# A change to a kernel

A Trainium2 kernel in raw Bass. Each change is traced through the code before it is run; then its result is given, and at the end why.

## The inputs

From the reference program:

~~~python
D_MODEL = 1024
BATCH = 1
SEQ = 256
DEPTH = 2
N_MIXERS = 4
N_HEADS = 8
HEAD_DIM = D_MODEL // N_HEADS
ROPE_THETA = 10000.0
Q_BLOCK = 128
HG_CHUNK = 64
DA_HALF = HEAD_DIM // 2
NSA_GROUPS = 2
NSA_HPG = N_HEADS // NSA_GROUPS
CMP_BLOCK = 32
CMP_STRIDE = 16
SLC_BLOCK = 64
SLC_TOPK = 16
WINDOW = 512
NSA_Q_BLOCK = 64
D_FF = 2816
N_EXPERTS = 8
TOP_K = 2
D_FF_EXPERT = 3584
MOE_BLOCK = 128
LN_EPS = 1e-5
NEG = -1e30
FORCE = 1e9
DEEPNORM_ALPHA = (2 * DEPTH) ** 0.25
DEEPNORM_BETA = (8 * DEPTH) ** -0.25
N_A_LAYERS = DEPTH // 2
N_B_LAYERS = DEPTH - N_A_LAYERS
CONV_WIDTH = 31
N_HEADS_2 = 16
HEAD_DIM_2 = D_MODEL // N_HEADS_2
D_FF_2 = 4 * D_MODEL
D_PLE = 256
EPS = 1e-6
NEG_BIG = -1e30
_drawn_inputs = setup_inputs
def setup_inputs(seed=0):
    out = dict(first_inputs(seed))
    for name, value in second_inputs(seed + 1).items():
        if name != "x":
            out[name + "_2"] = value
    return out
def setup_inputs(seed=0):
    import zlib
    import numpy as np
    out = dict(_drawn_inputs(seed))
    spreads = {}
    factors = {'hg_lb': 8.0,
     'hg_norm_g': 8.0,
     'da_norm_g': 8.0,
     'mix_norm_2': 3.388,
     'conv_b_pw1_2': 8.0,
     'conv_b_dw_2': 4.07,
     'conv_ln_g_2': 3.149,
     'conv_ln_b_2': 8.0,
     'conv_b_pw2_2': 2.697,
     'kv_norm_2': 6.17,
     'ple_norm_2': 8.0}
    for name, (base, spread) in spreads.items():
        noise = np.random.default_rng([zlib.crc32(name.encode()), seed]).standard_normal(out[name].shape)
        drawn = base * np.exp(spread * noise) if base else spread * noise
        out[name] = __import__('jax').numpy.asarray(drawn.astype(out[name].dtype))
    for name, factor in factors.items():
        out[name] = (out[name] * factor).astype(out[name].dtype)
    return out
~~~

## The kernel

This version passes the check below. Parts that the changes do not touch are left out, as marked.

~~~python
import math
from contextlib import ExitStack
import numpy as np
import concourse.bass as bass
from concourse import mybir
P = 128
D = 1024
SEQ = 256
NB = SEQ // P
KT = D // P
NH = 8
DEPTH = 2
W = 512
HALF = W // 2
# ... lines 15 to 34 left out
C_ID, C_AID, C_CAUS = 0, P, 2 * P
# ... lines 36 to 51 left out
def constant_table():
# ... lines 53 to 73 left out
    ang = (np.arange(SEQ, dtype=np.float32)[:, None] * inv[None, :]).astype(np.float32)
# ... lines 75 to 84 left out
class Plan:
# ... lines 86 to 93 left out
    def new_chunks(self, n, loads, half_last=False):
        first = self.chunk
        for c in range(first, first + n):
            for part in range(2):
                if (c, part) != (0, 0):
                    self.loaded[c % RING][part] += loads[c - first] if part == 0 or not half_last or c < first + n - 1 else 0
                    self.part_ready[c, part] = 16 * self.loaded[c % RING][part]
        self.chunk += n
        return first
    def use(self, chunk, part, told=None):
# ... lines 104 to 113 left out
    def use_mlp(self, chunks, down, g0):
        self.sums += NB
        for u in range(len(chunks) + 1):
# ... lines 117 to 119 left out
            if u >= 1:
                for x in down[u - 1]:
                    last = u == len(chunks) and x is down[u - 1][-1]
                    self.use(*x, ("acc", self.sums) if last else None)
# ... lines 124 to 142 left out
def _program(nc, t, ctx):
    def sb(name, shape, dt=F32):
        return ctx.enter_context(nc.sbuf_tensor(name, shape, dt))
    def sem(name):
        return ctx.enter_context(nc.semaphore(name))
    acc = ctx.enter_context(nc.psum_tensor("acc", [P, 4, W], F32))
    up = ctx.enter_context(nc.psum_tensor("up", [P, 2, W], F32))
    tp = ctx.enter_context(nc.psum_tensor("tp", [P, 2, W], F32))
    raw = sb("raw", [P, RAW, CH // 2])
# ... lines 152 to 159 stand in the diff
    half = sb("half", [P, 2, W])
    spare = raw[:, 2 * RING, :]
    wh = sb("wh", [P, SPLITS, CH // 2], F32R)
    wl = sb("wl", [P, SPLITS, CH // 2], F32R)
    hTh = sb("hTh", [P, 2, W], F32R)
    hTl = sb("hTl", [P, 2, W], F32R)
    arena = sb("arena", [P, 5, 2 * D])
    pe_parts = sb("pe_parts", [P, 2, W], F32R)
    vecs = sb("vecs", [P, 10, KT])
    cols, rowcols = vecs[:, 0:7, :], vecs[:, 7:10, :]
    wdw = sb("wdw", [P, KT, CONV])
    wr = sb("wr", [P, KT, NE])
    wf = sb("wf", [P, KT, NH2])
    wrh, wrl = (sb(n, [P, KT, NE], F32R) for n in ("wrh", "wrl"))
    wfh, wfl = (sb(n, [P, KT, NH2], F32R) for n in ("wfh", "wfl"))
    bnd = sb("bnd", [P, 2, 6])
    mv = sb("mv", [P, NB, 2])
    sc = sb("sc", [P, NB, 8])
    ss = sb("ss", [P, NB, NH])
    rs = sb("rs", [P, NB, NH])
    lam = sb("lam", [P, 4 * 64 + 8])
    gn = sb("gn", [P, P])
    att = sb("att", [P, 4, 8])
    few_rows = sb("few_rows", [P, 16 * NB * NE])
    rt = few_rows[:, :].rearrange("p (i b n) -> p i b n", i=16, b=NB)
    ex = lam[:, 0:8 * NE].rearrange("p (i n) -> p i n", i=8)
    slot = sb("slot", [P, NB, NE + MAX_EXTRA])
    gate = sb("gate", [P, NB, NE + MAX_EXTRA])
    extra = sb("extra", [P, 2 + MAX_EXTRA])
    extra_i = sb("extra_i", [P, 3 + MAX_EXTRA], I32)
    gs = lam[:, 260:261]
    fx = few_rows[:, :].rearrange("p (i b n) -> p i b n", i=8, b=NB)
    ncT = sb("ncT", [P, SEQ])
    few = ncT
    bf = sb("bf", [P, NH2])
    ident = cst[:, C_ID:C_ID + P]
# ... lines 196 to 204 left out
    as_cm = lambda a: a.rearrange("p (k n) -> p k n", k=KT)
# ... lines 206 to 208 left out
    lb_rows = arena[0:3 * KT, 0, 0:P]
    lb_cols = arena[:, 0, P:P + 4 * KT].rearrange("p (r k) -> p r k", r=4)
    lb_diag = arena[:, 0, D:2 * D].rearrange("p (k n) -> p k n", k=KT)
    lb_turned = acc[:, 0, 0:3 * KT].rearrange("p (r k) -> p r k", r=3)
# ... lines 213 to 216 left out
    hgS = [a.rearrange("p (s n) -> p s n", s=8)[:, 0:NS] for a in (flat(half[:, :, :]), lf[:, 0, :])]
    hgX = stage[:, 0, 0:P]
    hg_far = stage[:, 1, 0:2 * P].rearrange("p (i n) -> p i n", i=2)
    lev = hTh, hTl
    lfh, lfl = (a[:, :, :].rearrange("p k n -> p (k n)").rearrange("p (b n) -> p b n", b=NB) for a in (xTh, xTl))
# ... lines 222 to 228 left out
    xgh, xgl = xTh[:, :, 0:P], xTl[:, :, 0:P]
    y = as_tm(arena[:, 0, :])
    give_banks = [acc[:, 2, :], acc[:, 3, :], up[:, 0, :], up[:, 1, :]]
    kept = nc.dram_tensor("kept_rows", (SEQ, D), F32, kind="Internal").ap()
# ... lines 233 to 235 left out
    yeh, yel = xTh[:, :, P:2 * P], xTl[:, :, P:2 * P]
    pick = arena[:, 2, 0:2 * P].rearrange("p (b n) -> p b n", b=NB)
    give = arena[:, 2, 2 * P:4 * P].rearrange("p (b n) -> p b n", b=NB)
    pickT = hTl[:, 1, 0:2 * P]
    PADC = CONV - 1
    uT = flat(arena[:, 0:2, :])[:, 0:KT * (SEQ + PADC)].rearrange("p (k n) -> p k n", k=KT)
# ... lines 242 to 249 left out
    vec_rows = arena[0:10 * KT, 2, D:D + P]
    wdw_rows = arena[0:CONV, 0, D:2 * D]
    p_tm = [arena[:, 0, i * W:(i + 1) * W].rearrange("p (b n) -> p b n", b=NB) for i in range(DEPTH)]
    p_T = [half[:, i, :].rearrange("p (k n) -> p k n", k=2) for i in range(DEPTH)]
# ... lines 254 to 257 left out
    xq_first = [as_cm(flat(a[:, :, :])) for a in (hTh, hTl)]
    row_scale = [sc[:, b, 3:4] for b in range(NB)]
    def level_banks(n):
        return acc[:, 0:2, :] if n % 2 == 0 else tp[:, :, :]
# ... lines 262 to 266 left out
    def ring_k(c, n=KT):
# ... lines 268 to 281 left out
    FF_UNITS = D_FF // HALF
# ... lines 283 to 285 left out
    g_ff, t_ff = pl.take_steps([1] * (FF_UNITS * NB))
# ... lines 287 to 320 left out
    after = []
    for i in range(DEPTH):
# ... lines 323 to 337 left out
        d["g_ff"], d["t_ff"] = pl.take_steps([1] * NB + [0] * 14)
        pl.use_mlp([d["c_f"] + 2 * u for u in range(8)],
                   [[(d["c_f"] + 2 * u + 1, x) for x in range(2)] for u in range(8)], d["g_ff"])
        d["a_ff"] = NB * (8 + FF_UNITS + 4) + i * (16 + 2 * NB)
# ... lines 342 to 350 left out
    s_Th = sem("s_Th")
# ... lines 352 to 369 left out
    s_act = sem("s_act")
    s_st = sem("s_st")
    s_T = sem("s_T")
# ... lines 373 to 386 left out
    s_hid_hi, s_hid = sem("hidden_high"), sem("hidden_low")
# ... lines 388 to 412 left out
    told_by = {"used": s_used, "up": s_up, "acc": s_acc}
    def hidden(u, tile, tokens=slice(0, SEQ)):
        if u == 7:
            return [a[:, tile, tokens] for a in (xTh, xTl)]
        at = tile % 2 * SEQ
        return [a[:, tile // 2, at + tokens.start:at + tokens.stop] for a in (hTh, hTl)]
    def hidden_pair(u, x):
# ... lines 420 to 425 stand in the diff
        return ring[:, c % RING, part * (CH // 2):(part + 1) * (CH // 2)]
    block = ctx.enter_context(nc.Block())
    N_HGO, N_LN0, N_LN1, N_DAO, N_LN2 = (NB * i for i in range(5))
    N_CB, N_O, N_FIN = 5 * NB, 6 * NB, 7 * NB
    H_CV, H_F, H_G, H_Q, H_FIN = 0, (1, 4), (2, 5), 3, 6
    A_HG, A_FF, A_DA = 0, NB, 2 * NB
    A_PW2 = 3 * NB
    A_F0, A_O1, A_F1 = 4 * NB, 5 * NB, 6 * NB
    @block.sync
    def _(sp):
# ... lines 436 to 457 left out
        ld(ident, t["consts"][:, C_ID:C_ID + P], s_ident)
# ... lines 459 to 473 left out
        for u in range(FF_UNITS):
# ... lines 475 to 477 left out
            elif u == FF_UNITS - 1:
# ... lines 479 to 491 left out
        def load_half(at, t_, p, w, k, cols_, n, waits=True):
# ... lines 493 to 495 left out
            ld(raw[:, x % RAW, :].rearrange("p (k n) -> p k n", k=n), kp(w[k:k + n * P, cols_]), m_ready[x % RAW])
# ... lines 497 to 503 left out
        def expert(at, e, following):
# ... lines 505 to 507 left out
            for t_ in range(1, EU + 1):
                if t_ < EU:
                    load_gate_up(at, t_, (gate_w, up_w), t_)
                elif following is not None:
# ... lines 512 to 559 left out
    def _(pool):
# ... lines 561 to 571 left out
        with nc.allow_non_contiguous_dma(reason="small parameters"):
# ... lines 573 to 588 left out
            for i, s in enumerate(((t["ln_g"][0, 1], t["ln_b"][0, 1]), (t["ln_g"][1, 0], t["ln_b"][1, 0]),
# ... lines 590 to 594 left out
                if i == 1:
                    pool.wait_ge(at_og, NH * NB)
                    for x, a in enumerate((t["mix_norm_2"][0], t["mix_norm_2"][1], t["kv_norm_2"], t["ffn_norm_2"][0],
                                           t["ffn_norm_2"][1], t["ple_norm_2"][0], t["ple_norm_2"][1], t["conv_b_dw_2"][0],
                                           t["conv_ln_g_2"][0], t["conv_ln_b_2"][0])):
                        pool.dma_start(vec_rows[x * KT:(x + 1) * KT, :], a.rearrange("(k p) -> k p", p=P)).then_inc(s_rowform, 16)
                    pool.dma_start(wdw_rows, t["conv_w_dw_2"][0]).then_inc(s_rowform, 16)
            chain = 0
            def link(ins):
                nonlocal chain
                chain += 1
                ins.then_inc(p_ch, 1)
                pool.wait_ge(p_ch, chain)
# ... lines 608 to 661 left out
    def _(act):
        f = nc.scalar.activation
        chain = 0
        def link(ins):
            nonlocal chain
            chain += 1
            ins.then_inc(a_ch, 1)
            act.wait_ge(a_ch, chain)
        def copy_turn(t_, out, in_):
            act.wait_ge(s_T, t_ + 1)
            f(out, in_, ACT.Copy).then_inc(s_Te, 1)
# ... lines 673 to 678 left out
        def split(n=1):
            nonlocal nsplit
            for _ in range(n):
# ... lines 682 to 685 left out
                if q == 0:
                    act.wait_ge(s_first, 16)
                    f(wh[:, 0, 0:D], raw_half(0)[:, 0:D], ACT.Copy).then_inc(s_qh, 1)
                    act.wait_ge(s_second, 16)
                    f(wh[:, 0, D:2 * D], raw_half(0)[:, D:2 * D], ACT.Copy).then_inc(s_hi, 1)
# ... lines 691 to 697 left out
                f(wh[:, q % SPLITS, :], raw_half(q), ACT.Copy).then_inc(s_hi, 1)
                nsplit += 1
        def turn_hi(tt, out, in_, **kw):
            act.wait_ge(s_T, tt + 1)
            f(out, in_, ACT.Copy, **kw).then_inc(s_Th, 1)
        def to_channels(t0, gain=None, order=BLOCKS, places=range(2 * NB), hi=xTh):
            for x in places:
                b, q = order[x]
                tt = t0 + x
# ... lines 707 to 710 left out
                else:
                    act.wait_ge(s_T, tt + 1)
# ... lines 713 to 715 left out
        def step_copy(tt, dst, chunk, b, nk=4):
            copy_turn(tt, dst[:, nk * chunk:nk * chunk + nk, b * P:(b + 1) * P],
                      tp[:, tt % 2, 0:nk * P].rearrange("p (k n) -> p k n", k=nk))
        def step_copy_halves(tt, chunk, b, scale=1.0):
            act.wait_ge(s_T, tt + 1)
# ... lines 721 to 725 left out
        def step_act(g, out, in_, func, **kw):
            act.wait_ge(s_up, g + 1)
            f(out, in_, func, **kw).then_inc(s_act, 1)
            acts[0] += 1
# ... lines 730 to 743 left out
        def square_rows(stage, b):
# ... lines 745 to 748 left out
            f(squares, h[:, b, :], ACT.Square, accum_out=sc[:, b, 2:3]).then_inc(s_sq, 1)
# ... lines 750 to 752 left out
        def ple_out(n):
            act.wait_ge(s_pp, n + 1)
            f(p_out[:, n % 4 * W:(n % 4 + 1) * W], (acc[:, 0, :], acc[:, 1, :], up[:, 1, :], acc[:, 0, :])[n] if n < 4 else acc[:, n - 4, :],
              ACT.Copy).then_inc(s_ppe, 1)
        def last_squares(c, b):
# ... lines 758 to 760 left out
            f(squares[:, 0:W], h[:, b, c * W:(c + 1) * W], ACT.Square, accum_out=sc[:, b, 4 + c:5 + c]).then_inc(s_sq, 1)
# ... lines 762 to 765 left out
        def rows_from_sums(a0, blocks=range(NB)):
            for b in blocks:
                act.wait_ge(s_acc, a0 + b + 1)
                for q in range(2):
                    f(h[:, b, q * W:(q + 1) * W], acc[:, 2 * b + q, :], ACT.Copy).then_inc(s_h, 1)
# ... lines 771 to 779 left out
        for i, c in enumerate(HG_CHUNKS):
# ... lines 781 to 790 left out
            for b in range(NB):
                g = g_hg + NB * i + b
                func = ACT.Sigmoid if c in (2, 3, 6, 7) else ACT.Silu if c < 2 else ACT.Copy
                if g >= 2:
                    act.wait_ge(s_st, g - 1)
# ... lines 796 to 798 left out
            if i == 6:
                act.wait_ge(s_lbA, 1 + NB)
                f(lf_first[0], lf[:, :, 0:HALF], ACT.Copy).then_inc(hg_fh, 1)
                warm_up(ACT.Exp)
            if c in (2, 3):
                for b in range(NB):
                    act.wait_ge(s_lbD, 2 + (NB * (c - 2) + b) + 1)
                    f(lf[:, b, (c - 2) * W:(c - 1) * W], half[:, (g_hg + b) % 2, :], ACT.Ln).then_inc(s_lbA, 1)
# ... lines 807 to 811 left out
            if i == 3:
                act.wait_ge(s_big, 16)
                for b in range(NB):
                    f(lev[b][:, :, :], big[:, H_LEV + (1 - b) * P:H_LEV + (1 - b) * P + 2 * W].rearrange("p (a n) -> p a n", a=2),
                      ACT.Copy).then_inc(hg_lev, 1)
        act.wait_ge(s_lbA, 1 + 2 * NB)
        act.wait_ge(s_up, g_hg + 8 * NB)
        for n in range(NH * NB + 3):
            if n == 1:
                f(lfh[:, :, HALF:W], lf[:, :, HALF:W], ACT.Copy).then_inc(hg_fh, 1)
            elif 2 <= n < 2 + NB:
                f(lfh[:, n - 2, W:D], lf[:, n - 2, W:D], ACT.Copy).then_inc(hg_fh, 1)
# ... lines 824 to 827 left out
            if 3 <= n < NH * NB + 3:
# ... lines 829 to 831 left out
                if b == 0:
                    f(hgX, hg_cross, ACT.Copy).then_inc(hg_x, 1)
                f(up[:, m % 2, P:2 * P], up[:, m % 2, 0:P], ACT.Square, accum_out=ss[:, b, j:j + 1]).then_inc(hg_sq, 1)
# ... lines 835 to 840 left out
        def mlp(g0, ts, gate, width, down_halves, scale=None, after_turns=None, by_block=False):
            for u in range(len(ts) // NB):
# ... lines 843 to 849 left out
                last = u == len(ts) // NB - 1
# ... lines 851 to 853 left out
                for b in range(NB):
                    tt = ts[NB * u + b]
# ... lines 856 to 862 left out
        for w, w_hi in ((wr, wrh), (wf, wfh)):
            f(w_hi[:, :, :], w[:, :, :], ACT.Copy).then_inc(s_wh, 1)
        mlp(g_ff, t_ff, ACT.Silu, HALF, 1, by_block=True)
# ... lines 866 to 869 left out
        for c in range(6):
# ... lines 871 to 877 left out
            if c == 1:
                act.wait_ge(s_cst, 16)
                for part, src in ((ident_r, ident), (mask_r, causal[:, P:2 * P])):
                    f(part, src, ACT.Copy).then_inc(at_mask, 1)
# ... lines 882 to 891 left out
        for n in range(NA + 3):
            if n < NA:
                exps(n, n % NB, 0, pair_bank(n), 4)
            if 1 <= n <= NA:
# ... lines 896 to 898 left out
                f(half[:, m % 2, 0:w], tp[:, m % 2, 0:w], ACT.Copy).then_inc(at_Te, 1)
# ... lines 900 to 909 left out
        for i in range(DEPTH):
            f(half[:, i, :], up[:, i, :], ACT.Copy).then_inc(s_pTe, 1)
# ... lines 912 to 922 left out
        f(few[0:NE, :], up[0:NE, 0, 0:SEQ], ACT.Copy).then_inc(s_few, 1)
        act.wait_ge(s_turned_in, 1)
        f(vecs[:, :, :], tp[:, 0, 0:10 * KT].rearrange("p (a k) -> p a k", k=KT), ACT.Copy).then_inc(s_vecs, 1)
        f(wdw[:, :, :], tp[:, 1, 0:KT * CONV].rearrange("p (k j) -> p k j", j=CONV), ACT.Copy).then_inc(s_vecs, 1)
# ... lines 927 to 929 left out
        def split_half(at, t_, p):
# ... lines 931 to 938 left out
            f(wh[:, x % SPLITS, :], raw[:, x % RAW, :], ACT.Copy).then_inc(moe["hi"], 1)
        def gathered(at, q):
            act.wait_ge(moe["gath"], at(2, q + 1))
            f(xgh[:, 4 * q:4 * q + 4, :], acc[:, 2 + q, :].rearrange("p (k n) -> p k n", k=4), ACT.Copy).then_inc(moe["xgh"], 1)
        def turned_hidden(at, t_):
            act.wait_ge(moe["T"], at(EU, t_))
            f(hTh[:, 0, :], tp[:, 0, :], ACT.Copy).then_inc(moe["Th"], 1)
        def gate_act(at, t_):
            act.wait_ge(moe["gate"], at(EU, t_ + 1))
            wait_count(act, moe["st"], at(EU, t_))
            f(half[:, 0, :], up[:, 0, :], ACT.Silu).then_inc(moe["act"], 1)
        def expert_out(at):
            act.wait_ge(moe["down"], at(EU, EU))
            f(yeh, acc[:, 0:2, :].rearrange("p a (k n) -> p (a k) n", n=P), ACT.Copy, scale=gs[:, 0:1]).then_inc(moe["yeh"], 1)
        def expert(at, before, following):
            for t_ in range(1, EU + 1):
# ... lines 955 to 967 left out
                if t_ == 3 and before is None:
                    f(y, h[:, :, :], ACT.Copy, scale=ALPHA).then_inc(s_y, 1)
                if t_ == 5:
                    act.wait_ge(moe["turned"], at(1, 1))
                    f(pickT, tp[:, 1, 0:2 * P], ACT.Copy)
                    f(gs[:, :], tp[:, 1, 2 * P:2 * P + 1], ACT.Copy).then_inc(moe["pickT"], 1)
# ... lines 974 to 1020 left out
        def conv_sum(i):
            k = CV_PE[i]
            act.wait_ge(cv_tap, CONV * (i + 1))
            f(cT[:, k, :], acc[:, i, 0:SEQ], ACT.Identity, bias=rowcols[:, 0, k:k + 1]).then_inc(cv_sum, 1)
        def diagonals(xs):
            for x in xs:
# ... lines 1027 to 1030 left out
                f(diag[:, x % DIAGS, :], ident, ACT.Copy, scale=wdw[:, CV_PE[x // CONV], x % CONV:x % CONV + 1]).then_inc(cv_diag, 1)
        for c in range(4):
# ... lines 1033 to 1038 left out
            for b in range(NB):
# ... lines 1040 to 1042 left out
                f(half[:, b, HALF:W], half[:, b, HALF:W], ACT.Sigmoid).then_inc(s_act, 1)
# ... lines 1044 to 1053 left out
        for b in range(NB):
            for q in range(2):
                tt = T_cback + 2 * b + q
                copy_turn(tt, ctm[:, b, q * W:(q + 1) * W], tp[:, tt % 2, :])
        layer_norms()
        for b in range(NB):
            for q in range(2):
                tt = T_cn + 2 * b + q
                act.wait_ge(s_T, tt + 1)
                for k in range(4 * q, 4 * q + 4):
                    kk = slice((k % 4) * P, (k % 4 + 1) * P)
                    ins = f(stage[:, tt % 2, kk], tp[:, tt % 2, kk], ACT.Silu,
                            scale=rowcols[:, 1, k:k + 1], bias=rowcols[:, 2, k:k + 1])
                link(ins)
                f(xTh[:, 4 * q:4 * q + 4, b * P:(b + 1) * P], stage[:, tt % 2, :].rearrange("p (k n) -> p k n", k=4),
                  ACT.Copy).then_inc(s_Th, 1)
        split(2)
        for i, d in enumerate(after):
            if i == 1:
# ... lines 1073 to 1076 left out
                for c in range(4):
                    split()
                    if c == 1:
                        act.wait_ge(f_L, 1)
                        f(few[0:NH2, :], acc[0:NH2, 3, 0:SEQ], ACT.Copy).then_inc(s_few, 1)
                    if 1 <= c <= 2:
                        for b in range(NB):
                            tt = d["t_kv"][NB * (c - 1) + b]
                            act.wait_ge(s_T, tt + 1)
                            for z in kz:
                                ins = f(z[:, 4 * (c - 1):4 * c, b * P:(b + 1) * P],
                                        tp[:, tt % 2, :].rearrange("p (k n) -> p k n", k=4), ACT.Copy)
# ... lines 1089 to 1099 left out
                f(ncT[0:NH2, :], acc[0:NH2, 1, 0:SEQ], ACT.Copy, scale=-1.0).then_inc(f_ct, 1)
# ... lines 1101 to 1114 left out
                for n in range(NA + 2):
                    if n < NA:
                        exps(n, n % NB, NA, at_s[:, n % 2], 2)
                    if 1 <= n <= NA:
# ... lines 1119 to 1121 left out
                        f(half[:, m % 2, 0:w], tp[:, m % 2, 0:w], ACT.Copy).then_inc(at_Te, 1)
# ... lines 1123 to 1127 left out
                rows_from_sums(A_O1, [1])
            else:
                to_channels(d["T_f"], 3, places=BLOCK[0])
                split(1)
            to_channels(d["T_f"], 3 + i, places=BLOCK[1])
            split(1)
            hidden_freed = lambda u, x: pl.told[pl.halves.index((d["c_f"] + 2 * (u - 1) + 1, 1 if u == 1 else x))]
# ... lines 1135 to 1149 stand in the diff
                step_act(d["g_ff"] + b, half[:, b, :], up[:, b, :], ACT.Relu)
# ... lines 1151 to 1157 stand in the diff
                    activated(u, x)
                    if u == 7:
                        squared(u, x)
                split(2 if u == 7 else 3)
                if u < 7:
                    for x in range(2):
                        squared(u, x)
# ... lines 1165 to 1176 left out
            for c in range(2):
# ... lines 1178 to 1182 left out
                for b in range(NB):
                    if c == 0 and b == 1:
                        split()
                    if i == 1 and c == 1 and b == 1:
                        for n in range(2):
                            act.wait_ge(s_up, d["g_p"] + 4 + n)
                            cols_ = slice(n * HALF, (n + 1) * HALF)
                            f(half[:, b, cols_], (up[:, b, 0:HALF], acc[:, 0, 0:HALF])[n], ACT.Sigmoid, scale=row_scale[b]).then_inc(s_act, 1)
# ... lines 1191 to 1193 left out
                    step_act(d["g_p"] + NB * c + b, half[:, b, :], up[:, b, :], ACT.Sigmoid, scale=row_scale[b])
# ... lines 1195 to 1204 left out
        for b in range(NB):
            act.wait_ge(s_r, NB * H_FIN + b + 1)
            f(o[:, b, 0:W], o[:, b, 0:W], ACT.Copy, scale=row_scale[b]).then_inc(s_finA, 1)
    @block.vector
    def _(dve):
        V = nc.vector
        chain = 0
        def link(ins):
            nonlocal chain
            chain += 1
            ins.then_inc(d_ch, 1)
            dve.wait_ge(d_ch, chain)
        acts = [0]
        def wait_act():
            acts[0] += 1
            dve.wait_ge(s_act, acts[0])
# ... lines 1221 to 1305 left out
        def turn_lo(out, hi, in_):
            wait_turn()
            V.tensor_tensor(out, in_, hi.bitcast(F32), ALU.subtract).then_inc(s_Te, 1)
        def to_channels(t0, gain=None, src=None, order=BLOCKS, places=range(2 * NB), parts=(xTh, xTl)):
            for i in places:
                b, q = order[i]
                tt = t0 + i
# ... lines 1313 to 1346 left out
        for i, c in enumerate(HG_CHUNKS):
            if i < 7:
                split()
            for b in range(NB):
# ... lines 1351 to 1358 left out
                if c in (2, 3):
# ... lines 1360 to 1365 left out
                    dve.sem_inc(s_st, 1)
                elif c < 2:
                    V.tensor_copy(st, hf).then_inc(s_st, 1)
                elif c < 6:
                    V.tensor_copy(v[:, b, (c - 4) * W:(c - 3) * W], hf).then_inc(s_st, 1)
                else:
                    V.tensor_tensor(o[:, b, (c - 6) * W:(c - 5) * W].rearrange("p (j n) -> p j n", n=P),
                                    hf.rearrange("p (j n) -> p j n", n=P),
                                    gn[:, :].unsqueeze(1).broadcast_to([P, 4, P]), ALU.mult).then_inc(s_st, 1)
                last_turn[g % 2] = t_hg[s] if t_hg[s] is not None else last_turn[g % 2]
            e3 = lb_cols
            if i == 2:
# ... lines 1378 to 1382 left out
                V.tensor_tensor(lb_diag, ident.unsqueeze(1).broadcast_to([P, KT, P]),
                                e3[:, 3, :].unsqueeze(2).broadcast_to([P, KT, P]), ALU.mult).then_inc(lb_D, 1)
            if i < 7:
                split()
            if i == 0:
# ... lines 1388 to 1392 left out
                V.tensor_tensor(e3[:, 0:3, :], e3[:, 0:3, :], e3[:, 3:4, :].broadcast_to([P, 3, KT]), ALU.subtract).then_inc(s_lbD, 1)
# ... lines 1394 to 1440 left out
        def mlp(g0, ts, width, off, down_halves, scale=None, after_turns=None, by_block=False):
            for u in range(len(ts) // NB):
                if u > 0 or not by_block:
                    split()
                for b in range(NB):
# ... lines 1446 to 1456 left out
                    ins.then_inc(s_st, 1)
                last = u == len(ts) // NB - 1
# ... lines 1459 to 1481 left out
        mlp(g_ff, t_ff, HALF, HALF, 1, by_block=True)
# ... lines 1483 to 1489 left out
        for s in range(12):
# ... lines 1491 to 1506 left out
            if c < 4:
# ... lines 1508 to 1519 left out
                dve.sem_inc(s_st, 1)
            else:
                V.tensor_copy(v[:, b, (c - 4) * W:(c - 3) * W], src).then_inc(s_st, 1)
# ... lines 1523 to 1609 left out
        def turned_hidden(at, t_):
            dve.wait_ge(moe["Th"], at(EU, t_))
            V.tensor_tensor(hTl[:, 0, :], tp[:, 0, :], hTh[:, 0, :].bitcast(F32), ALU.subtract).then_inc(moe["Te"], 1)
        def gate_times_up(at, t_):
            dve.wait_ge(moe["act"], at(EU, t_ + 1))
            dve.wait_ge(moe["up"], at(EU, t_ + 1))
            V.tensor_tensor(stage[:, 0, :], half[:, 0, :], up[:, 1, :], ALU.mult).then_inc(moe["st"], 1)
# ... lines 1617 to 1620 left out
        def add(at, n, bank):
# ... lines 1622 to 1624 left out
            V.tensor_tensor(yb, yb, bank, ALU.add).then_inc(moe["added"], 1)
        def expert(at, before, following, column, by_dma=False):
# ... lines 1627 to 1705 left out
        for s in range(8):
# ... lines 1707 to 1719 left out
            V.tensor_tensor(stage[:, g % 2, 0:HALF], hf[:, 0:HALF], hf[:, HALF:W], ALU.mult).then_inc(s_st, 1)
# ... lines 1721 to 1752 left out
        for i, d in enumerate(after):
            if i == 1:
# ... lines 1755 to 1758 left out
                for s in range(8):
# ... lines 1760 to 1771 left out
                    V.tensor_scalar(dst, up[:, g % 2, :], row_scale[b], None, ALU.mult).then_inc(s_st, 1)
# ... lines 1773 to 1795 left out
                for s in range(4):
# ... lines 1797 to 1802 left out
                    V.tensor_scalar(stage[:, g % 2, :], up[:, g % 2, :], HD2 ** -0.5, row_scale[s % NB], ALU.mult, ALU.mult).then_inc(s_st, 1)
                    if s == 1:
                        split(2)
                for n in range(NA + 3):
                    if n < NA:
# ... lines 1808 to 1812 left out
                        for c in range(2):
                            ins = V.scalar_tensor_tensor(at_s[:, n % 2, c, 0:w], score_banks(n)[:, c, 0:w],
                                                         cb[:, b, 2 * j + c:2 * j + c + 1], causal[:, SEQ - w:SEQ],
# ... lines 1816 to 1834 left out
                dve.sem_inc(s_norm, NB)
                to_channels(d["T_o"])
                split(3)
            if i == 1:
                to_channels(d["T_f"], 4, places=BLOCK[0])
            split(1)
            to_channels(d["T_f"], 3 + i, places=BLOCK[1])
# ... lines 1842 to 1850 stand in the diff
                dve.wait_ge(s_hid_hi, hidden_no(i, u, x))
                V.tensor_tensor(lo, stage[:, x, :], hi.bitcast(F32), ALU.subtract).then_inc(s_hid, 1)
            def sums_scaled(b):
                dve.wait_ge(s_acc, (A_F1 if i else A_F0) + b + 1)
                for q in range(2):
                    hb = h[:, b, q * W:(q + 1) * W]
                    V.scalar_tensor_tensor(hb, acc[:, 2 * b + q, :], row_scale[b], hb, ALU.mult, ALU.add).then_inc(s_h, 1)
            for b in range(NB):
                if b == 1:
                    split()
# ... lines 1861 to 1867 stand in the diff
                    squared(u, x)
                    if u == 7:
                        low(u, x)
                split(2 if u == 7 else 3)
                if u < 7:
                    for x in range(2):
                        low(u, x)
# ... lines 1875 to 1890 left out
            for s in range(4):
# ... lines 1892 to 1900 left out
                if i == 1 and s == 3:
                    for n in range(2):
                        cols_ = slice(n * HALF, (n + 1) * HALF)
                        hb = h[:, b, c * W + n * HALF:c * W + (n + 1) * HALF]
                        wait_act()
                        link(V.tensor_tensor(stage[:, g % 2, cols_], half[:, g % 2, cols_],
                                             p_rows[:, b, c * W + n * HALF:c * W + (n + 1) * HALF], ALU.mult))
                        link(V.tensor_tensor(hb, hb, stage[:, g % 2, cols_], ALU.add))
                        V.scalar_tensor_tensor(stage[:, g % 2, cols_], hb, 1.0, hb, ALU.mult, ALU.mult,
# ... lines 1910 to 1912 left out
                link(V.tensor_tensor(stage[:, g % 2, :], half[:, g % 2, :], p_rows[:, b, c * W:(c + 1) * W], ALU.mult))
                hb = h[:, b, c * W:(c + 1) * W]
                link(V.tensor_tensor(hb, hb, stage[:, g % 2, :], ALU.add))
                dve.sem_inc(s_st, 1)
# ... lines 1917 to 1945 left out
    def _(pe):
        mm = nc.tensor.matmul
        def turn_bank(tt):
            if tt >= 2:
                pe.wait_ge(s_Te, tt - 1)
        def turn_place(t0, src, x, order=BLOCKS):
            b, q = order[x]
            tt = t0 + x
            turn_bank(tt)
            for k in range(4):
                ins = nc.tensor.transpose(tp[:, tt % 2, k * P:(k + 1) * P], src[:, b, (4 * q + k) * P:(4 * q + k + 1) * P], ident)
            ins.then_inc(s_T, 1)
        def keep_busy(bank, n):
            for _ in range(n):
                mm(bank[:, 0:P], ident, ident, start=True, stop=True)
# ... lines 1961 to 1975 left out
        def few_columns(n, w_hi, w_lo, done, bank=up[:, 0, :]):
            for k in range(KT):
                for i, (w, x) in enumerate(((w_hi, xTh), (w_lo, xTh), (w_hi, xTl))):
                    ins = mm(bank[0:n, 0:SEQ], w[:, k, :], x[:, k, :], start=(k == 0 and i == 0),
                             stop=(k == KT - 1 and i == 2))
# ... lines 1981 to 1989 left out
        def half_products(out, b, w, part, start=True, second=None, first_block=None, before_low=None):
            hi, lo = (a[:, :, b * P:(b + 1) * P] for a in (xTh, xTl)) if b > 0 or first_block is None else first_block
            for k in range(4):
                if k == 2 and second is not None:
                    second()
                x = 4 * part + k
                mm(out, hi[:, x, :], w[0][:, k, :], start=start and x == 0, stop=False)
                mm(out, lo[:, x, :], w[0][:, k, :], start=False, stop=False)
            if before_low is not None:
                before_low()
            for k in range(4):
# ... lines 2001 to 2011 stand in the diff
        def xT_part(t0, order, b, part):
            pe.wait_ge(s_Te, t0 + order.index((b, part)) + 1)
        def unit(g0, c, t0, behind=None, order=BLOCKS, middle=None, bank_read=None, first_block=None, last_by_half=False):
            for part in range(2):
                q, w = next_half(4)
                if q == 0:
# ... lines 2018 to 2020 left out
                for b in range(NB):
# ... lines 2022 to 2024 left out
                    if part == 0 and g >= 2:
                        if bank_read is None:
                            pe.wait_ge(s_st, g - 1)
                        else:
                            bank_read(g)
                    if last_by_half and b == NB - 1:
                        for n, bank in enumerate((up[:, g % 2, 0:HALF], acc[:, 0, 0:HALF])):
                            ins = half_products(bank, b, [a[:, :, n * HALF:(n + 1) * HALF] for a in w], part)
# ... lines 2033 to 2046 left out
        def unit_by_block(g0, t0, enter, first_block=None):
            halves = [next_half(4) for _ in range(2)]
            for b in range(NB):
                g = g0 + b
                enter(b, 0)
                if g >= 2:
                    pe.wait_ge(s_st, g - 1)
                for part, (q, w) in enumerate(halves):
# ... lines 2055 to 2061 left out
                    elif b == NB - 1:
                        ins.then_inc(s_used, 1)
        def project(g0, ts, chunks, t0, nk, enter=None, order=BLOCKS, middle=None, before_last=None, bank_read=None,
                    first_block=None, last_by_half=False):
            def behind(c):
                for b in range(NB):
                    s = NB * c + b
                    if s >= 0 and ts[s] is not None:
                        turn_step(g0 + s, ts[s], nk)
# ... lines 2071 to 2083 left out
        def out_product(t0, inside_last=None):
# ... lines 2085 to 2092 left out
            for b in range(NB):
                for part, (q, w) in enumerate(halves):
# ... lines 2095 to 2099 left out
                    elif b == NB - 1:
                        ins.then_inc(s_used, 1)
        def mlp(g0, ts, t0, tiles, down_halves, enter=None, order=BLOCKS, before_last=None, inside_last=None):
            units = len(ts) // NB
            def down(u, b, q, w, x, ready, inside=None):
                if ready:
                    pe.wait_ge(s_Te, ts[NB * u + b] + 1)
                for k in range(2):
# ... lines 2108 to 2110 left out
                    for n in range(2):
                        c_ = slice(n * W, (n + 1) * W)
                        for part in (hTh, hTl):
                            mm(acc[:, 2 * b + n, :], part[:, b, t_], w[0][:, k, c_], start=False, stop=False)
                pe.wait_ge(s_lo, q + 1)
                for k in range(2):
                    t_ = slice((2 * x + k) * P, (2 * x + k + 1) * P)
                    for n in range(2):
                        ins = mm(acc[:, 2 * b + n, :], hTh[:, b, t_], w[1][:, k, n * W:(n + 1) * W], start=False,
# ... lines 2120 to 2151 left out
        def bound_turn(part):
            if part == 1:
                pe.wait_ge(s_lb, 16)
                nc.tensor.transpose(acc[:, 0, 0:3 * KT], lb_rows, ident[0:3 * KT, 0:3 * KT]).then_inc(lb_T, 1)
# ... lines 2156 to 2174 left out
        project(g_hg, t_hg, 8, T_x, 4, middle=lambda c: {0: bound_turn, 3: bound_rows, 7: first_levels}.get(c), bank_read=lambda g: pe.wait_ge(s_act, g - 1))
# ... lines 2176 to 2263 left out
        def da_read(g):
            if g - 2 - g_da < 4 * NB:
                pe.wait_ge(da_rotated, g - 1 - g_da)
            else:
                pe.wait_ge(s_st, g - 1)
        project(g_da, t_da, 6, T_da, 4, enter_da, bank_read=da_read, middle=lambda c: first_da if c == 5 else None)
        pe.wait_ge(s_st, g_da + 12)
# ... lines 2271 to 2288 left out
        for n, bank in enumerate((acc[:, 0, :], acc[:, 1, :], up[:, 1, :])):
# ... lines 2290 to 2372 left out
        def give_back(at, b, banks):
            pe.wait_ge(moe["pickT"], at(1, 1))
            for n, bank in enumerate(banks):
                mm(bank, pickT[:, b * P:(b + 1) * P], yeh[:, 4 * n:4 * n + 4, :], start=True, stop=False)
                mm(bank, pickT[:, b * P:(b + 1) * P], yel[:, 4 * n:4 * n + 4, :], start=False, stop=True).then_inc(moe["give"], 1)
# ... lines 2378 to 2383 left out
        def expert(at, before, following, by_dma=False):
# ... lines 2385 to 2429 left out
        def turn_ready(t0, stage, places, order=BLOCKS):
# ... lines 2431 to 2447 left out
        def taps(i):
            k = CV_PE[i]
            for j in range(CONV):
                x = CONV * i + j
                pe.wait_ge(cv_diag, x + 1)
                mm(acc[:, i, 0:SEQ], diag[:, x % DIAGS, :], uT[:, k, j:j + SEQ], start=(j == 0),
# ... lines 2454 to 2465 left out
        for b in range(NB):
            for q in range(2):
                tt = T_cback + 2 * b + q
                turn_bank(tt)
                for k in range(4):
                    ins = nc.tensor.transpose(tp[:, tt % 2, k * P:(k + 1) * P], cT[:, 4 * q + k, b * P:(b + 1) * P], ident)
                ins.then_inc(s_T, 1)
        residual(ident)
        turn_rows(T_cn, ctm, normed(N_CB), (up[:, 0, :], 18))
        out_product(T_cn, lambda: turn_ready(after[0]["T_f"], H_F[0], BLOCK[0]))
        for i, d in enumerate(after):
            if i == 1:
# ... lines 2478 to 2480 left out
                def gate_logits(part):
                    if part == 0:
                        few_columns(NH2, wfh, wfl, f_L, acc[:, 3, :])
                    else:
                        pe.wait_ge(s_few, 2)
                        for b in range(NB):
                            ins = nc.tensor.transpose(acc[:, 2, b * NH2:(b + 1) * NH2], few[0:NH2, b * P:(b + 1) * P], ident[0:NH2, 0:NH2])
# ... lines 2488 to 2501 left out
                def enter_q(b, part):
# ... lines 2503 to 2505 left out
                    if (b, part) == (0, 1):
                        pe.wait_ge(f_D, 3)
                        for z in range(NB):
                            ins = nc.tensor.transpose(acc[0:NH2, 1, z * P:(z + 1) * P], fx[:, 5, z, :], ident)
# ... lines 2510 to 2520 left out
                def fox_turns(m, b):
                    for c in range(2):
                        for kb in range(b + 1):
                            at = (c * (b + 1) + kb) * P
                            ins = nc.tensor.transpose(tp[:, m % 2, at:at + P], at_p[:, m % 2, c, kb * P:(kb + 1) * P], ident)
                    return ins
                def fox_outs(m, j, b):
                    for c in range(2):
                        for kb in range(b + 1):
                            at = (c * (b + 1) + kb) * P
                            ins = mm(acc[:, m % 2, c * HD2:(c + 1) * HD2], half[:, m % 2, at:at + P],
# ... lines 2532 to 2534 left out
                residual(ident, [1])
                turn_rows(d["T_o"], o, normed(N_O))
                residual(ident, [0])
                out_product(d["T_o"], lambda: turn_ready(d["T_f"], H_F[1], BLOCK[0]))
            def enter_ff(b, part):
                if (b, part) == (0, 1):
                    turn_ready(d["T_f"], H_F[i], BLOCK[1])
            def hidden_unit(u):
                for part in range(2):
# ... lines 2544 to 2570 stand in the diff
                if u > 0 and b == 0:
                    pe.wait_ge(s_hid, hidden_no(i, u, x))
                def rows_of(tile):
                    if u == 0:
                        return [a[:, b, tile * P:(tile + 1) * P] for a in (hTh, hTl)]
                    return hidden(u, tile, slice(b * P, (b + 1) * P))
                for k in range(2):
# ... lines 2578 to 2590 left out
            unit_by_block(d["g_ff"], d["T_f"], enter_ff)
# ... lines 2592 to 2600 left out
            for b in range(NB):
                for x, (q, w) in enumerate(halves):
# ... lines 2603 to 2606 left out
                    elif b == NB - 1:
# ... lines 2608 to 2614 left out
            project(d["g_p"], [None] * 4, 2, d["T_g"], 4, enter_gate,
                    bank_read=lambda g: pe.wait_ge(s_act, d["a_ff"] + 16 + g - 1 - d["g_p"]), last_by_half=i == 1, middle=lambda c: turn_first if i == 0 and c == 1 else None)
# ... lines 2617 to 2622 left out
def declare(nc, inputs):
# ... lines 2624 to 2630 left out
    t["out"] = nc.dram_tensor("out", (1, SEQ, D), F32, kind="ExternalOutput").ap()
# ... lines 2632 to 2639 left out
~~~

## The check

Each version is built for the chip and then run in the instruction-level simulator with its race detector on. The run must end, and the outputs must be finite and agree with the reference within bounds. A version can fail by a data race, a semaphore race, a deadlock, NaN or inf, wrong values, a read of memory that it has not written, or a refusal by the build. The simulator fills memory that was never written with NaN and refuses most reads of bytes that still belong to an earlier tile. The race detector takes semaphore waits and drains, with what follows from them, as order. Queue order serves between TensorE's matmuls and transposes, except in the row-tile case below; on another engine it does not order a compute instruction's write after an earlier compute instruction's read, whatever the distance. It also counts as data races, when nothing orders them, two engines on one PSUM bank and 32-partition quadrant, reads included; two matmuls from different row tiles of one tiling mode into one bank and quadrant; and two Pool instructions in which different Q7 cores both read or both write the same 16 partitions, the cores being counted from each operand's start partition. A wait on an engine's compute instruction covers its earlier compute instructions. Most reads of SBUF or PSUM bytes last written under another tensor's name are refused, padding included.

## Change 1, to the kernel above

~~~diff
--- before.py
+++ after.py
@@ -152,8 +152,8 @@
     ring = raw[:, 0:2 * RING, :].rearrange("p (c a) n -> p c (a n)", a=2)
     cst = sb("cst", [P, C_END])
     h = sb("h", [P, NB, D])
-    xTh = sb("xTh", [P, KT, SEQ], F32R)
-    xTl = sb("xTl", [P, KT, SEQ], F32R)
+    xT = sb("xT", [P, 2, KT, SEQ], F32R)
+    xTh, xTl = xT[:, 0], xT[:, 1]
     big = sb("big", [P, H_END])
     rows = big[:, 0:2 * D]
     stage = sb("stage", [P, 2, W])
@@ -420,6 +420,8 @@
         if u == 7:
             return [flat(a[:, 2 * x:2 * x + 2, :]) for a in (xTh, xTl)]
         return [a[:, x, :] for a in (hTh, hTl)]
+    def hidden_banks(x):
+        return (up, tp)[x]
     hidden_no = lambda i, u, x: 14 * i + 2 * (u - 1) + x + 1
     def raw_half(q):
         c, part = pl.halves[q]
@@ -1135,15 +1137,13 @@
             def activated(u, x):
                 g = d["g_ff"] + NB * u + x
                 act.wait_ge(s_st, g - 1)
-                if u > 1:
-                    act.wait_ge(s_hid_hi, hidden_no(i, u - 1, x))
-                step_act(g, half[:, x, :], up[:, x, :], ACT.Relu)
+                step_act(g, half[:, x, :].rearrange("p (a n) -> p a n", a=2), hidden_banks(x)[:, :, SEQ:W], ACT.Copy)
             def squared(u, x):
-                act.wait_ge(s_act, d["a_ff"] + NB * u + x + 1)
+                act.wait_ge(s_st, d["g_ff"] + NB * u + x + 1)
                 if u < 7:
                     told, count = hidden_freed(u, x)
                     act.wait_ge(told_by[told], count)
-                f(hidden_pair(u, x)[0], half[:, x, :], ACT.Square).then_inc(s_hid_hi, 1)
+                f(hidden_pair(u, x)[0], stage[:, x, :], ACT.Copy).then_inc(s_hid_hi, 1)
             for b in range(NB):
                 if b == 1:
                     split()
@@ -1151,7 +1151,7 @@
             split()
             for b in range(NB):
                 tt = d["t_ff"][b]
-                turn_hi(tt, hTh[:, b, :], tp[:, tt % 2, :])
+                turn_hi(tt, hTh[:, b, :], acc[:, b, :])
             for u in range(1, 8):
                 split()
                 for x in range(2):
@@ -1842,9 +1842,15 @@
             split(1)
             def squared(u, x):
                 wait_act()
+                if u > 0:
+                    both = half[:, x, :].rearrange("p (a n) -> p a n", a=2)
+                    link(V.tensor_tensor(both, both, hidden_banks(x)[:, :, 0:SEQ], ALU.add))
                 if u > 1:
                     dve.wait_ge(s_hid, hidden_no(i, u - 1, x))
-                V.tensor_tensor(stage[:, x, :], half[:, x, :], half[:, x, :], ALU.mult).then_inc(s_st, 1)
+                if u == 0:
+                    V.tensor_tensor(stage[:, x, :], half[:, x, :], half[:, x, :], ALU.mult).then_inc(s_st, 1)
+                else:
+                    V.scalar_tensor_tensor(stage[:, x, :], half[:, x, :], 0.0, half[:, x, :], ALU.max, ALU.mult).then_inc(s_st, 1)
             def low(u, x):
                 hi, lo = hidden_pair(u, x)
                 dve.wait_ge(s_st, d["g_ff"] + NB * u + x + 1)
@@ -1861,7 +1867,7 @@
                 squared(0, b)
             split()
             for b in range(NB):
-                turn_lo(hTl[:, b, :], hTh[:, b, :], tp[:, d["t_ff"][b] % 2, :])
+                turn_lo(hTl[:, b, :], hTh[:, b, :], acc[:, b, :])
             for u in range(1, 8):
                 split()
                 for x in range(2):
@@ -2001,11 +2007,13 @@
                 x = 4 * part + k
                 ins = mm(out, hi[:, x, :], w[1][:, k, :], start=False, stop=x == KT - 1)
             return ins
-        def turn_step(g, tt, nk):
+        def turn_step(g, tt, nk, bank=None):
             pe.wait_ge(s_st, g + 1)
-            turn_bank(tt)
+            if bank is None:
+                turn_bank(tt)
+                bank = tp[:, tt % 2, :]
             for k in range(nk):
-                ins = nc.tensor.transpose(tp[:, tt % 2, k * P:(k + 1) * P], stage[:, g % 2, k * P:(k + 1) * P], ident)
+                ins = nc.tensor.transpose(bank[:, k * P:(k + 1) * P], stage[:, g % 2, k * P:(k + 1) * P], ident)
             ins.then_inc(s_T, 1)
         def xT_ready(b, t0):
             pe.wait_ge(s_Te, t0 + 2 * b + 2)
@@ -2544,27 +2552,27 @@
                     q, w = next_half(4)
                     pe.wait_ge(s_hi, q + 1)
                     for tile in range(4):
-                        if part == 0 and tile % 2 == 0:
-                            pe.wait_ge(s_act, d["a_ff"] + NB * u + tile // 2 - 1)
-                        out = up[:, tile // 2, tile % 2 * SEQ:(tile % 2 + 1) * SEQ]
+                        if part == 0 and u == 1 and tile < 2:
+                            pe.wait_ge(s_act, d["a_ff"] + tile + 1)
+                        elif part == 0 and u > 1 and tile % 2 == 0:
+                            pe.wait_ge(s_st, d["g_ff"] + NB * (u - 1) + tile // 2 + 1)
+                        out = hidden_banks(tile // 2)[:, tile % 2, :]
                         cols_ = slice(tile * P, (tile + 1) * P)
                         for k in range(4):
-                            first = part == 0 and k == 0 and tile % 2 == 0
-                            x = 4 * part + k
-                            mm(out, w[0][:, k, cols_], xTh[:, x, :], start=first, stop=False)
-                            mm(out, w[0][:, k, cols_], xTl[:, x, :], start=False, stop=False)
+                            mm(out.rearrange("p (a n) -> p a n", a=2), w[0][:, k, cols_], xT[:, :, 4 * part + k, :],
+                               start=part == 0 and k == 0, stop=False)
                         if tile == 0:
                             pe.wait_ge(s_lo, q + 1)
                         for k in range(4):
-                            last = part == 1 and k == 3 and tile % 2 == 1
-                            ins = mm(out, w[1][:, k, cols_], xTh[:, 4 * part + k, :], start=False, stop=last)
+                            ins = mm(out[:, 0:SEQ], w[1][:, k, cols_], xTh[:, 4 * part + k, :], start=False,
+                                     stop=part == 1 and k == 3)
                         if part == 1 and tile % 2 == 1:
                             ins.then_inc(s_up, 1)
                     if part == 0:
                         ins.then_inc(s_used, 1)
                         if u == 1:
                             for b in range(NB):
-                                turn_step(d["g_ff"] + b, d["t_ff"][b], 4)
+                                turn_step(d["g_ff"] + b, d["t_ff"][b], 4, acc[:, b, :])
             def down(u, b, q, w, x, inside=None):
                 if u == 0 and x == 0:
                     pe.wait_ge(s_Te, d["t_ff"][b] + 1)
~~~

### Trace

1. The hunks, in order.
- Hunk 1: `xTh` and `xTl` become views of one tensor `xT` [P, 2, KT, SEQ], with the same bytes in total.
- Hunk 2: `hidden_banks(x)` gives `up` for x=0 and `tp` for x=1, two PSUM banks each.
- Hunk 3 (ACT): `activated` copies columns 256:512 of two banks into `half`. `squared` waits on `s_st` and copies `stage` to the high part.
- Hunk 4 (ACT): `turn_hi` reads `acc[:, b, :]` instead of `tp`.
- Hunk 5 (DVE): `squared` adds columns 0:256 into `half`, then forms max(half, 0)·half.
- Hunk 6 (DVE): `turn_lo` reads `acc[:, b, :]`.
- Hunk 7 (PE): `turn_step` takes an optional bank and then skips `turn_bank`.
- Hunk 8 (PE): `hidden_unit` uses one bank per tile, 512-wide products and new waits. The turns of unit 0 go to `acc[:, b, :]`.

2. Is the new moving operand legal? `xT[:, :, 4 * part + k, :]` is [P, 2, 256], which is 512 columns. The output `out` is one full bank seen as [P, 2, 256]. The Trainium skill allows 128×512 moving and 512 fp32 in one bank, so this fits. Partitions come from dim 0.

3. Accumulation. In each bank the matmul with part=0, k=0 has start=True, covers all 512 columns and clears only its own bank. The later `w[1]` product adds to `out[:, 0:SEQ]`. Columns 0:256 then hold hi·xh + lo·xh and columns 256:512 hold hi·xl; their sum is the old value. The old code put two tiles in a bank with one start; now each bank is one tile, so no group clears another.

4. Arithmetic of the activation. Unit u≥1 has half = columns 256:512, then half += columns 0:256, linked through `d_ch`. `scalar_tensor_tensor(…, 0.0, half, ALU.max, ALU.mult)` gives relu squared. The add has one PSUM input, which is within the VectorE limit. The tile order in `half` is (a n) with a = tile % 2, the same as `hidden_pair` expects.

5. Reuse of `half` and `stage`. `activated(u, x)` waits for s_st ≥ g−1 with g = g_ff + 2u + x, which is exactly the increment of `squared(u−1, x)`. For u=2, x=0 that is g_ff+3, the third increment. DVE writes `stage[:, x]` at u>1 after `hidden_no(i, u − 1, x)` on `s_hid`, which `low` raises after waiting on `s_hid_hi`; ACT's new read of `stage` is therefore covered. At u=1 the last readers of `stage` are the transposes. They precede the part-1 matmul that raises `s_up`, and `s_up` precedes `s_act`, which DVE waits on.

6. Reuse of `up` and `tp` by PE. At u=1, tiles 0 and 1 wait for s_act ≥ a_ff+1 and a_ff+2, the reads of `up[:, 0]` and `up[:, 1]`. At u=2, tile 0 waits for s_st ≥ g_ff+3 and tile 2 for g_ff+4. These are `squared(1, 0)` and `squared(1, 1)`, and through `wait_act` they cover ACT's read too. At u=7 the form is the same with g_ff+13 and g_ff+14.

7. First write of `tp` at u=1, tile 2: who read it last? The `T_f` turns did, read by ACT and then by DVE's low parts. The u=0 products need every low part of `xT`, so PE has consumed their `s_Te` counts already. The enter lines are left out, but unit 0's activations have been waited for, and its products depend on that data.

8. `squared(7, x)` writes `xT` while PE may still be in part 1. For x=0 it writes k = 0, 1 and for x=1 k = 2, 3. Part 1 reads k = 4 to 7. The `s_up` increments come in part 1, after all of part 0, so the bytes are disjoint.

9. Next, the `acc` turns. PE in `hidden_unit(1)`, after part 0, puts block 0's transposes in acc bank 0 and block 1's in acc bank 1. ACT reads bank 0 then bank 1 (`turn_hi`), and DVE reads bank 0 then bank 1 (`turn_lo`, raising `s_Te`). Before the turns, `acc` held earlier sums whose reads fed `h` and hence `T_f`, so those are past.

10. What overwrites these banks? `down(0, b, …)` accumulates into banks 2b and 2b+1: `sums_scaled` reads `acc[:, 2 * b + q, :]`. So down(0, 0) writes banks 0 **and 1**. Its printed wait is `if u == 0 and x == 0: pe.wait_ge(s_Te, d["t_ff"][b] + 1)`. With b=0 this is satisfied once DVE has done `turn_lo` for block 0. Block 1's turn in acc bank 1 may still be waiting for `turn_lo` of b=1. In the old code the turns sat in `tp` and one wait per block was enough.

11. Does some other wait order `turn_lo(b=1)` before down(0, 0)? One candidate is `s_lo` of the weight halves. PE's order of halves follows `use_mlp`: u0p0, u0p1, u1p0, u1p1, d0p0, d0p1. DVE must have split u0p0 and u0p1 before `squared(0, 0)`, because that activation needs both. At b=1 there is one `split()` (u1p0 at the latest), then another `split()` (u1p1 at the latest), and only then the two `turn_lo`. So `s_lo` for u1p1, waited on in part 1, does not cover any `turn_lo`.

12. The half d0p0 is split on DVE at the top of u=1 at the latest, perhaps after the turns. PE waits for a half's `s_lo` only before its low product, as the printed `pe.wait_ge(s_lo, q + 1)` in `hidden_unit` shows; the high products go first. Waiting on `s_hi` covers at most ACT's `turn_hi`, never DVE's read of bank 1. The remaining part-1 waits are `s_hi` and `s_lo` of u1p1. The body of `down` from line 2578 and lines 2592 to 2600 are left out, so a further wait there cannot be excluded; none is printed.

13. Does queue order help? PE and DVE are separate engines, and the Trainium skill says two engines on one bank × quadrant collide, with reads counted. The write of bank 1 by down(0, 0) against DVE's read of `acc[:, 1, :]` is both a write after an unordered read and a bank conflict.

14. Later turns into `tp` use `turn_bank` with `s_Te`, which no longer covers the hidden reads of `tp`. `T_g` turns need rows of `h`, which come after down(7) and hence after `squared(7, x)`; that closes.

15. Weighing. The waits for `up`, `tp`, `half` and `stage` are consistent, and the arithmetic is right. The one open place is acc bank 1: the wait in `down` is indexed by block while the product for block 0 spans two banks, one of which holds block 1's turn. The race detector should report it whenever DVE's second `turn_lo` has no path to that matmul. A data race is forecast.

Verdict before the run: it fails with a data race (chance of passing: 17 in 100).

### Result

The version failed with a data race.

~~~text
PsumBankConflict: PSUM bank conflict (core 0): PE WRITE(acc) and the earlier Activation READ(acc) both use PSUM bank 1, partitions 0-31, and nothing orders them: the earlier instruction is Activation instruction #1105 and engine PE is only synchronized with Activation instructions through #1104.
Prior Instruction I-3636 : ACT Activation wait:S[s_T]>=88 out=[dt.float32r@hTh_set+512:[[1024, 128], [1, 512]]] in=[dt.float32@acc_set+512:[[2048, 128], [1, 512]], 0, 1, 0] func=ActivationFunctionType.Copy  update:S[s_Th]++1
Current Instruction I-14326 :  PE Matmult out=[dt.float32@acc_set+512:[[2048, 128], [1, 512]]] in=[dt.float32r@wh_set+2560:[[6144, 128], [1, 512]], dt.float32r@hTh_set:[[1024, 128], [1, 128]]] start_tensor_calc=True stop_tensor_calc=False tile_size=(128, 128) tile_position=(0, 0) 
~~~

## Trying a fix

Step 10 found it. The message's Activation READ of `acc_set+512` is `turn_hi` for block 1 (s_T>=88); the PE WRITE is `down(0, 0)`, n = 1, in bank 1. Its wait needs block 1's `s_Te`, which comes after both engines' reads.

~~~diff
--- before.py
+++ after.py
@@ -2576,5 +2576,5 @@
             def down(u, b, q, w, x, inside=None):
                 if u == 0 and x == 0:
-                    pe.wait_ge(s_Te, d["t_ff"][b] + 1)
+                    pe.wait_ge(s_Te, d["t_ff"][NB - 1] + 1)
                 if u > 0 and b == 0:
                     pe.wait_ge(s_hid, hidden_no(i, u, x))
~~~

The last `turn_lo` reads `hTh` from the last `turn_hi`, so its `s_Te` increment likely orders both engines' reads of bank 1 before `down(0, 0)`. Both turns are issued in `hidden_unit(1)` before that product, so the longer wait closes no cycle. No space or count changes. The remaining risk is a second fault in later units, in the overlap of unit 7's writes to `xT` with part 1, or in the bounds; a pass is likely. Chance of passing: 82 in 100.

The patched version passed the check.

The run confirms that waiting for block 1's `s_Te` before `down(0, 0)` removes the conflict and that the check finds no second fault; the patched version was not run on a chip. The patch cures the fault. It gives up the overlap of block 0's first products with block 1's reads, and leaves the wait at b=1 redundant. That `s_Te` follows ACT's read, and that the write has n = 1, rest partly on left-out lines.

## Why change 1 failed

The rule is the checker's: two engines on one bank and quadrant need an order, reads included. Before the change the turned tiles lay in `tp`, which these products do not write, so a wait for the product's own block was enough. A chip is exposed too: the Trainium skill's PSUM page gives `PSUM_COLLISION` and wrong data for overlapping accesses, and the starting matmul could overwrite a tile not yet read.

The trace in hindsight. Step 10 decided it, and the prediction of a data race held. Steps 12, 13 and 15 develop the pair with DVE's second `turn_lo`; the message names ACT's `turn_hi` instead. The DVE read likely follows that one in `s_Th` order and was exposed too, but is not reported. Step 12 left open whether `s_hi` orders `turn_hi` and whether `down` holds an unseen wait; the message shows that nothing ordered block 1's `turn_hi` before the write. Steps 7 and 14, which rested partly on left-out lines, met no contradiction: the patched version passed.

To carry over. When an intermediate tile moves into a PSUM tensor that later holds accumulators, list the banks each product writes and check that the waits before it, with what follows from them, cover every earlier read of those banks and quadrants by another engine, not only the read with the same block index.
